# A change to a kernel

A Trainium2 kernel in raw Bass. Each change is traced through the code before it is run; then its result is given, and at the end why.

## The inputs

From the reference program:

~~~python
D_MODEL = 2048
BATCH = 1
SEQ = 256
DEPTH = 1
CHUNK = 64
D_MIX = D_MODEL
D_LRU = D_MIX // 2
D_POOL = D_MIX - D_LRU
LRU_HEADS = 16
LRU_HEAD_DIM = D_LRU // LRU_HEADS
CONV_WIDTH = 4
LRU_C = 8.0
POOL_WINDOWS = (2, 4, 8, 16)
POOL_GROUPS = len(POOL_WINDOWS)
POOL_GROUP_DIM = D_POOL // POOL_GROUPS
D_FF = ((8 * D_MODEL + 3 * 256 - 1) // (3 * 256)) * 256
N_MOD = 6
EPS = 1e-6
N_HEADS_MLA = 8
Q_LORA_RANK = 512
KV_LORA_RANK = 512
QK_NOPE_DIM = 128
QK_ROPE_DIM = 64
QK_HEAD_DIM = QK_NOPE_DIM + QK_ROPE_DIM
V_HEAD_DIM = 128
MLA_WIDTH = N_HEADS_MLA * V_HEAD_DIM
N_HEADS_SB = 8
SB_HEAD_DIM = 128
SB_WIDTH = N_HEADS_SB * SB_HEAD_DIM
D_FF_2 = -(-8 * D_MODEL // (3 * 256)) * 256
D_IN = Q_LORA_RANK + KV_LORA_RANK + QK_ROPE_DIM + 3 * SB_WIDTH + 2 * D_MODEL
Q_BLOCK = 128
ROPE_THETA = 10000.0
_drawn_inputs = setup_inputs
def setup_inputs(seed=0):
    out = dict(first_inputs(seed))
    for name, value in second_inputs(seed + 1).items():
        if name != "x":
            out[name + "_2"] = value
    return out
def setup_inputs(seed=0):
    import zlib
    import numpy as np
    out = dict(_drawn_inputs(seed))
    spreads = {}
    factors = {'g_norm_mix': 3.612,
     'b_conv': 4.468,
     'b_rg_a': 8.0,
     'b_rg_i': 8.0,
     'ls_pool': 2.705,
     'g_norm_ffn': 3.661,
     'g_norm1_2': 7.178,
     'g_norm2_2': 4.204,
     'g_q_latent_2': 8.0,
     'g_kv_latent_2': 8.0,
     'g_q_head_2': 8.0,
     'g_k_head_2': 8.0}
    for name, (base, spread) in spreads.items():
        noise = np.random.default_rng([zlib.crc32(name.encode()), seed]).standard_normal(out[name].shape)
        drawn = base * np.exp(spread * noise) if base else spread * noise
        out[name] = __import__('jax').numpy.asarray(drawn.astype(out[name].dtype))
    for name, factor in factors.items():
        out[name] = (out[name] * factor).astype(out[name].dtype)
    return out
~~~

## The kernel

This version passes the check below. Parts that the changes do not touch are left out, as marked.

~~~python
import numpy as np
from contextlib import ExitStack
import concourse.bass as bass
from concourse import mybir
F32 = mybir.dt.float32
F32R = mybir.dt.float32r
I32 = mybir.dt.int32
ALU = mybir.AluOpType
ACT = mybir.ActivationFunctionType
AX_X = mybir.AxisListType.X
T = 256
D = 2048
P = 128
KT = D // P
D_FF = 5632
# ... lines 16 to 18 left out
COLS = 512
ADA_COLS = 1024
NF = D_FF // COLS
# ... lines 22 to 35 left out
ND = NF - 1
# ... lines 37 to 45 left out
def native_before(s):
    return sum(max(0, min(s, last) - first) for first, last in NATIVE)
# ... lines 48 to 66 left out
POOL_LO = (2 * U_FFN2 + 64, 2 * U_FFN2 + 64 + 24 * (NF - 5))
def on_pool(s):
    return POOL_LO[0] <= s < POOL_LO[1] and (s - POOL_LO[0]) % 3 == 2
# ... lines 70 to 80 left out
class Count:
    def __init__(self):
        self.at, self.start, self.per, self.turn = 0, 0, 0, None
    def enter(self, turn, per):
        self.start, self.per, self.turn = self.at, per, turn
    def leave(self, turns):
        assert self.at - self.start == self.per, (self.at - self.start, self.per)
        self.at, self.per = self.start + self.per * turns, 0
    def value(self, more=0, times=1, over=1):
        n = (self.at + more) // over * times
        if not self.per:
            return n
        assert self.per % over == 0
        return self.turn * (self.per // over * times) + n
class Counts:
    def __init__(self):
        self.unit, self.sub = Count(), Count()
        self.A, self.B, self.C = Count(), Count(), Count()
        self.ada, self.ada_group = Count(), Count()
        self.gate, self.hid = Count(), Count()
        self.quad, self.chain = Count(), Count()
        self.lows, self.pool_lows = Count(), Count()
        self.all = dict(unit=self.unit, sub=self.sub, A=self.A, B=self.B, C=self.C, ada=self.ada,
                        ada_group=self.ada_group, gate=self.gate, hid=self.hid, quad=self.quad, chain=self.chain,
                        lows=self.lows, pool_lows=self.pool_lows)
    def enter(self, turn, **per):
        for name, count in self.all.items():
            count.enter(turn, per.get(name, 0))
    def leave(self, turns):
        for count in self.all.values():
            count.leave(turns)
# ... lines 112 to 118 left out
def build(nc, x, c_rows, positions, rows_src, weights, ada_w, base_const, att_const, rg_a, rg_i, w_pool, out):
    w_in, w_out, w_gate, w_up, w_down, w_in2, w_uq, w_ukv, w_pa, w_pb, w_out2, w_ffin2, w_ffout2 = weights
    with ExitStack() as ctx:
# ... lines 122 to 146 left out
        YF = place("YF", [P, KT, T])
        RAW = [place(f"RAW{i}", [P, 4, COLS]) for i in range(4)]
        WHI = [place(f"WHI{i}", [P, 2, COLS], F32R) for i in range(2)]
        WLO = [place(f"WLO{i}", [P, 2, COLS], F32R) for i in range(2)]
        WHI.append(WHI2)
        WLO.append(WLO2)
# ... lines 153 to 189 left out
        BAND = [yf[:, WIDE * n:WIDE * (n + 1)] for n in range(5)]
        LEFT, RIGHT = ([yf[:, 5 * WIDE + 272 * n + at:5 * WIDE + 272 * n + at + w] for n in range(4)]
                       for at, w in ((0, 144), (144, 128)))
        POOLED = [YF[:, 12:16, :], R[:, 16:20, :]]
        FT = [tiles(48 + 2 * n, 2).rearrange("p (a b) -> p a b", a=4) for n in range(4)]
        GT_ROW, GF_ROW = tiles(24, 8), tiles(32, 8)
        TMP = tiles(40, 4).rearrange("p (a b) -> p a b", a=2)
        JUNK = [tiles(44, 2), tiles(46, 2)]
        GAINED = [tiles(56 + 4 * n, 4).rearrange("p (a b) -> p a b", a=2) for n in range(2)]
        SS, RS, MS = SM[:, 32:48], SM[:, 48:52], SM[:, 52:56]
        RS1, TOTAL = SM[:, 48:50], SM[:, 56:58]
        SUM8 = SM[:, 16:24]
        TINY = SM[:, 63:64]
        SUMS = SS.rearrange("p (g t n) -> p g t n", g=2, t=2)
        chunk = lambda t, n: t[:, :, n * 512:(n + 1) * 512]
        row = lambda t, n: t[:, n * 512:(n + 1) * 512].rearrange("p (a b) -> p a b", a=1).to_broadcast([P, 2, 512])
        KR = lambda hp, a: 28 + 2 * (hp % 2) + a
        gf_at = COL["g_norm_final"]
        gf_row = next(src for block_at, r, n, c0, c1, src in rows_src if (block_at * P + r, n) == (gf_at, KT))\
            .rearrange("(o r) n -> o (r n)", o=1)
# ... lines 210 to 216 stand in the diff
        ada_op, ada_red, ada_bias = sem("ada_op"), sem("ada_red"), sem("ada_bias")
        yf_quad, h_hi, h_quad = sem("yf_quad"), sem("h_hi"), sem("h_quad")
        xhat, x_turned, xt_in, mc_done = sem("xhat"), sem("x_turned"), sem("xt_in"), sem("mc_done")
        ft_in, h_tb, x_half = sem("ft_in"), sem("h_tb"), sem("x_half")
        ft_two, h_two = sem("ft_two"), sem("h_two")
        act_chain, dve_chain, pool_chain = sem("act_chain"), sem("dve_chain"), sem("pool_chain")
        mix_w, base_in, c_in, con_in, pos_in, rows_in, x_rows = (
            sem(n) for n in ("mix_w", "base_in", "c_in", "con_in", "pos_in", "rows_in", "x_rows"))
        c_t, prm_t, prm_ready, praw_zero, cact = (
            sem(n) for n in ("c_t", "prm_t", "prm_ready", "praw_zero", "cact"))
        sq_ready, ms_ready, rt_ready = (sem(n) for n in ("sq_ready", "ms_ready", "rt_ready"))
        x_step, x_gained, gf_in = sem("x_step"), sem("x_gained"), sem("gf_in")
        row_mm, row_ev, row_out, gt_row = sem("row_mm"), sem("row_ev"), sem("row_out"), sem("gt_row")
        gate_done, up_done, hid_t, hid_hi, hid_lo = (
            sem(n) for n in ("gate_done", "up_done", "hid_t", "hid_hi", "hid_lo"))
        conv_step, lam_done, c8_done, rg_mm, rg_sig, a_done, tanh_done, gelu_done, m2_done, root_done = (
            sem(n) for n in ("conv_step", "lam_done", "c8_done", "rg_mm", "rg_sig", "a_done", "tanh_done",
                             "gelu_done", "m2_done", "root_done"))
        conv_first, ix_done = sem("conv_first"), sem("ix_done")
        bands, pooled_mm, pooled, pool_mm, pool_ev = (
            sem(n) for n in ("bands", "pooled_mm", "pooled", "pool_mm", "pool_ev"))
        lat_sq, lat_ss, lat_ms, lat_rt, lat_ev, ang_done, trig_done = (
            sem(n) for n in ("lat_sq", "lat_ss", "lat_ms", "lat_rt", "lat_ev", "ang_done", "trig_done"))
        lat_folded, hd_folded = sem("lat_folded"), sem("hd_folded")
        z_mm, z_dve, z_act, sp_done, u_mm, w_dve, a_act, y_mm, y_ev = (
            sem(n) for n in ("z_mm", "z_dve", "z_act", "sp_done", "u_mm", "w_dve", "a_act", "y_mm", "y_ev"))
        hd_sq, hd_ss, hd_ms, hd_rt, rope_in, rope_swap, hd_scaled = (
            sem(n) for n in ("hd_sq", "hd_ss", "hd_ms", "hd_rt", "rope_in", "rope_swap", "hd_scaled"))
        s_mm, s_dve, p_act, p_dve, pt_mm, pt_ev, o_mm, o_ev = (
            sem(n) for n in ("s_mm", "s_dve", "p_act", "p_dve", "pt_mm", "pt_ev", "o_mm", "o_ev"))
        s_out = sem("s_out")
        tiny_set = sem("tiny_set")
        m_turned = sem("m_turned")
        ctx.enter_context(nc.allow_non_contiguous_dma("column blocks of the weights"))
        block = ctx.enter_context(nc.Block())
        @block.sync
        def _(sp):
            c = Counts()
            def slot_free():
                last = 2 * (c.unit.at - 4)
                if any(first <= last < end for first, end in NATIVE):
                    sp.wait_ge(pe_sub, last + 2)
                elif last >= 0:
# ... lines 260 to 266 stand in the diff
                slot = slot_free()
                sp.dma_start(RAW[slot][:, :, :], w[:, bass.ds(k, 4), bass.ds(col, COLS)]).then_inc(raw_in[slot], 16)
            def group(w, col, kq=4):
                for q in range(kq):
                    load(w, 4 * q, col)
            def row_to_dram(k):
                sp.wait_ge(row_ev, k + 1)
                sp.dma_start(row_dram[k:k + 1, :].rearrange("o (r n) -> (o r) n", n=P), ROW16[:, :]).then_inc(row_out, 16)
            def row_from_dram(k, freed, value):
                sp.wait_ge(freed, value)
                sp.wait_ge(row_out, 16 * (k + 1))
                sp.dma_start(GT_ROW, row_dram[k:k + 1, :].to_broadcast([P, D])).then_inc(gt_row, 16)
            def ffn(k, wg, gcol, wu, ucol, wd):
                def gate_up(i):
                    group(wg, gcol + i * COLS)
                    group(wu, ucol + i * COLS)
                def down(i):
                    for n in range(4):
                        load(wd, i * 4, n * COLS)
                gate_up(0)
                gate_up(1)
                down(0)
                if k == 3:
                    for i in range(2, NF - 2):
                        gate_up(i)
                        down(i - 1)
                else:
                    with sp.Fori(2, NF - 2) as i:
                        c.enter(i - 2, unit=12)
                        gate_up(i)
                        down(i - 1)
                    c.leave(NF - 4)
                gate_up(NF - 2)
                row_to_dram(k)
                for n in range(4):
                    load(wd, (NF - 3) * 4, n * COLS)
                    if n == 0:
                        row_from_dram(k, x_step, 4 * k)
                gate_up(NF - 1)
                for f, n in DOWN_LAST:
                    load(wd, (NF - 2 + f) * 4, n * COLS)
            sp.dma_start(BASE[:, :], base_const).then_inc(base_in, 16)
            for n, source in enumerate(c_rows):
                sp.dma_start(CRAW[16 * n:16 * n + 16, :], source).then_inc(c_in, 16)
            for tb in range(2):
                sp.dma_start(X[:, tb, :], x[tb * P:(tb + 1) * P, :]).then_inc(x_rows, 16)
            sp.wait_ge(ada_op, 4)
# ... lines 314 to 330 left out
            with sp.Fori(0, 2) as i:
                c.enter(i, unit=8)
                group(w_in2, OFF + i * 1024)
                group(w_in2, OFF + 512 + i * 1024)
            c.leave(2)
            slot = slot_free()
            dst = RAW[slot][:, :, :].rearrange("p a (b n) -> p (a b) n", n=P)
            for half in (0, 64):
                sp.dma_start(dst[:, :, half:half + 64], w_in2[:, :, 1024:1088]).then_inc(raw_in[slot], 16)
            row_to_dram(2)
            with sp.Fori(3, 7) as i:
                c.enter(i - 3, unit=8)
                group(w_in2, OFF + i * 1024)
                group(w_in2, OFF + 512 + i * 1024)
            c.leave(4)
            def heads(w, per, at, n, first, count):
                slot = slot_free()
                for k in range(4):
                    sp.dma_start(RAW[slot][:, k, :].rearrange("p (h n) -> p h n", n=n),
                                 w[:, k, :].rearrange("p (h m) -> p h m", m=per)[:, first:first + count, at:at + n])\
                        .then_inc(raw_in[slot], 16)
# ... lines 352 to 358 left out
            with sp.Fori(0, 2) as i:
                c.enter(i, unit=4)
                group(w_pb, i * 2 * COLS, 2)
                group(w_pb, i * 2 * COLS + COLS, 2)
            c.leave(2)
# ... lines 364 to 371 left out
            assert c.unit.at == N_UNITS
            for n in range(4):
                for tb in range(2):
                    if n < 3 or tb:
                        sp.wait_ge(x_step, 12 + n + 1)
                    else:
                        sp.wait_ge(x_half, 4)
                    sp.dma_start(out[tb * P:(tb + 1) * P, n * 512:(n + 1) * 512], X[:, tb, n * 512:(n + 1) * 512])\
                        .then_inc(s_out, 16)
            sp.wait_ge(s_out, 8 * 16)
        EXTRA = {U_KPE: 1, **{U_LAT + n: 3 for n in range(7)}}
        def landed(eng, c):
            n = c.unit.at
            extra = sum(v for u, v in EXTRA.items() if u % 4 == n % 4 and u <= n)
            eng.wait_ge(raw_in[n % 4], c.unit.value(0, times=16, over=4) + 16 * (1 + extra))
        @block.gpsimd
        def _(pool):
            c = Counts()
            def ada(layer, col):
                for k in range(KT):
                    if layer == 0:
                        slot = ada_slot(c.ada.at)
                        if slot >= 8 and ada_uses(c.ada.at) == 0:
# ... lines 395 to 397 left out
                    else:
                        slot = c.ada.at % 4
                        pool.wait_ge(ada_op, c.ada.value(-3))
                    pool.dma_start(ADA[slot], ada_w[layer][:, k, bass.ds(col, ADA_COLS)])\
                        .then_inc(ada_in[slot], 16)
                    c.ada.at += 1
            def ada_quad(q):
                for k in range(KT):
                    slot = c.ada.at % 8
                    if c.ada.at >= 8:
                        pool.wait_ge(ada_op, c.ada.value(-7))
                    pool.dma_start(ADA[slot].rearrange("p (w n) -> p w n", w=2),
                                   ada_w[0][:, k, :].rearrange("p (w n) -> p w n", w=6)[:, 0:2, q * 512:(q + 1) * 512])\
                        .then_inc(ada_in[slot], 16)
# ... lines 412 to 419 left out
            for n, w in enumerate((rg_a, rg_i)):
                dst = tiles(48 + 4 * n, 4).rearrange("p (t j) -> p t j", j=P)
                for half in range(2):
                    pool.dma_start(dst[64 * half:64 * half + 64, :, 64 * half:64 * half + 64], w[half])\
                        .then_inc(mix_w, 16)
            pool.dma_start(tiles(56, 8).rearrange("p (g n) -> p g n", n=T), w_pool).then_inc(mix_w, 16)
            for b in (4, 5, 6, 7, 8, 9, 10, 11):
                ada(0, b * ADA_COLS)
            pool.wait_ge(x_step, 4)
            pool.dma_start(GF_ROW, gf_row.to_broadcast([P, D])).then_inc(gf_in, 16)
            with pool.Fori(0, 10) as i:
                c.enter(i, ada=KT)
                ada(1, i * ADA_COLS)
            c.leave(10)
            pool.wait_ge(ada_op, c.ada.value())
            pool.dma_start(CON, att_const).then_inc(con_in, 16)
            pool.dma_start(tiles(73, 1).bitcast(I32), positions.to_broadcast([P, T])).then_inc(pos_in, 16)
            pool.wait_ge(free["B"], B_PROJ + 2)
            for g in (10, 11):
                ada(1, g * ADA_COLS)
            def lows(n):
                for s in range(n):
# ... lines 442 to 454 stand in the diff
        def _(act):
            c = Counts()
            def step(ins):
                c.chain.at += 1
                ins.then_inc(act_chain, 1)
                act.wait_ge(act_chain, c.chain.value())
            def hi(n=1):
                for _ in range(n):
                    half, slot = c.sub.at % 2, c.unit.at % 4
                    j, deep = ring(c.sub.at)
                    if half == 0:
                        landed(act, c)
                    if c.sub.at >= 26:
# ... lines 468 to 473 stand in the diff
                act.wait_ge(pe_sub, c.sub.value(-2))
                nc.scalar.activation(dst, flat(pair), func).then_inc(free[pair], 1)
            def split(waits, src=YF, first=0):
                for q, (s, v) in enumerate(waits, first):
                    act.wait_ge(s, v)
                    nc.scalar.activation(H[:, 4 * q:4 * q + 4, 0:T], src[:, 4 * q:4 * q + 4, :], ACT.Copy)\
                        .then_inc(h_hi, 1)
            def split_merged(n):
                act.wait_ge(m_turned, n + 1)
                nc.scalar.activation(H[:, 4 * MERGED[n]:4 * MERGED[n] + 4, 0:T], four("D"), ACT.Copy).then_inc(h_hi, 1)
            squared = Count()
            def squares(n, ready, value):
                act.wait_ge(ready, value)
                if squared.at:
                    act.wait_ge(sq_ready, squared.value())
                squared.at += 1
                for tb in range(2):
                    ins = nc.scalar.activation(JUNK[tb], X[:, tb, n * 512:(n + 1) * 512], ACT.Square,
                                               accum_out=SS[:, 4 * tb + n:4 * tb + n + 1])
                ins.then_inc(sq_ready, 1)
# ... lines 494 to 515 left out
            def root(k, tb):
                act.wait_ge(ms_ready, 2 * k + tb)
                nc.scalar.activation(RS[:, 2 * tb:2 * tb + 2], MS[:, 2 * tb:2 * tb + 2], ACT.Sqrt, scale=1.0 / D)\
# ... lines 519 to 521 left out
            def affine_first(q):
                act.wait_ge(mc_done, q + 1)
                for t in range(4):
                    at = 4 * q + t
                    ins = nc.scalar.activation(XT[q][:, t, :], XT[q][:, t, :], ACT.Identity, scale=MC[:, at:at + 1],
                                               bias=MOD[:, at:at + 1])
                ins.then_inc(h_hi, 1)
            def affine(k, n, shift, pairs):
# ... lines 530 to 533 left out
                for t in range(4):
                    if n in (0, 2) and t == 2:
                        ins.then_inc(ft_two, 1)
                    ins = nc.scalar.activation(FT[n % 4][:, t, :], PAIR[pairs[q % 2]][:, tb, t * P:(t + 1) * P],
                                               ACT.Identity, scale=MC[:, 4 * q + t:4 * q + t + 1],
# ... lines 539 to 561 left out
            def gate_row(k):
# ... lines 563 to 565 left out
                nc.scalar.activation(ROW16[:, :], MISC[0:KT, 0:P], ACT.Copy).then_inc(row_ev, 1)
            def win_body(tile, skip=0, before=ACT.Copy, func=ACT.Copy):
# ... lines 568 to 573 left out
                        copy_out("A", at(0), func)
            def ffn(k, skip, final=False):
                def gate():
                    act.wait_ge(pe_sub, c.sub.value(-2))
                    if c.gate.at:
                        act.wait_ge(hid_t, c.gate.value())
                    nc.scalar.activation(G, flat("A"), ACT.Silu).then_inc(gate_done, 1)
                    c.gate.at += 1
                def hidden(dst=HID):
                    act.wait_ge(hid_t, c.hid.value(1))
                    nc.scalar.activation(dst[:, :, 0:T], four("B"), ACT.Copy).then_inc(hid_hi, 1)
                    c.hid.at += 1
                def body(skip=0, subs=24, previous=True, rows=False):
                    for s in range(skip, subs):
                        hi()
                        if s == 6 and previous:
                            hidden()
                        if s == 10:
                            gate()
                        if s == 8 and rows:
                            gate_row(k)
                body(skip=skip, subs=16, previous=False)
                body()
                with act.Fori(2, NF - 2) as i:
                    c.enter(i - 2, unit=12, sub=24, hid=1, gate=1)
                    body()
                c.leave(NF - 4)
                body(rows=True)
                body(subs=16)
                for s in range(16):
                    hi()
                    if s == 0 and final:
                        root_table(1)
                    if s == 4:
                        hidden(HID_LAST)
                    if s in (9, 11) and final:
                        squares((s - 9) // 2, x_step, 4 + (s - 9) // 2 + 1)
                    if s in (10, 12) and final:
                        squares_gained((s - 10) // 2)
                    if s == 14 and final:
                        squares(2, x_step, 4 + 3)
                    if s == 15 and final:
                        squares_gained(2)
            act.wait_ge(c_t, 1)
            nc.scalar.activation(CA[:, :], MISC[:, 0:32], ACT.Silu).then_inc(cact, 1)
            for block_at, r, n, c0, c1, src in rows_src:
                if block_at == BLOCKS - 1:
                    act.wait_ge(praw_zero, 1)
                act.dma_start(PRAW[r:r + n, block_at, c0:c1], src).then_inc(rows_in, 16)
# ... lines 623 to 625 left out
            for q in range(4):
                act.wait_ge(x_turned, q + 1)
                nc.scalar.activation(XT[q], four("DC"[q % 2]), ACT.Copy).then_inc(xt_in, 1)
# ... lines 629 to 632 left out
            step(nc.scalar.activation(soft, soft, ACT.Exp, scale=-1.0))
# ... lines 634 to 636 left out
            c.unit.at, c.sub.at = 12, 24
            def conv_first_tap(t):
                nc.scalar.activation(R[:, 24 + t, :], R[:, t, :], ACT.Identity, scale=tap(3, t),
# ... lines 640 to 646 left out
            def pooled_out(n):
                act.wait_ge(pooled_mm, n + 1)
                nc.scalar.activation(POOLED[n], four("C"), ACT.Copy).then_inc(pooled, 1)
            def pool_out(n):
                for t in range(4):
                    act.wait_ge(pool_mm, 4 * n + t // 2 * 2 + 2)
                    at = COL["ls_pool"] + 4 * n + t
                    nc.scalar.activation(YF[:, 8 + 4 * n + t, :], four("C")[:, t, :], ACT.Copy, scale=PRM[:, at:at + 1])\
# ... lines 655 to 657 left out
            nc.scalar.activation(tiles(0, 4), flat("A"), ACT.Copy).then_inc(free["A"], 1)
            hi(2)
            act.wait_ge(pe_sub, 22)
            nc.scalar.activation(tiles(4, 4), flat("B"), ACT.Copy).then_inc(free["B"], 1)
# ... lines 662 to 666 left out
            for s in range(2, 24):
                hi()
                if s == 2:
                    nc.scalar.activation(tiles(16, 4), flat("C"), ACT.Copy).then_inc(free["C"], 1)
# ... lines 671 to 677 left out
                if s in (17, 18):
                    act.wait_ge(c8_done, 1)
                    act.wait_ge(rg_sig, 8)
                    for t in range(4 * (s - 17), 4 * (s - 17) + 4):
                        nc.scalar.activation(R[:, t, :], R[:, 32 + t, :], ACT.Exp, scale=SM[:, t:t + 1])\
# ... lines 683 to 687 left out
                if s in (21, 22):
                    act.wait_ge(a_done, 8)
                    for t in range(4 * (s - 21), 4 * (s - 21) + 4):
                        nc.scalar.activation(R[:, 32 + t, :], R[:, 32 + t, :], ACT.Tanh, scale=SM[:, t:t + 1])\
# ... lines 692 to 696 left out
            nc.scalar.activation(tiles(12, 4), flat("A"), ACT.Copy).then_inc(free["A"], 1)
            act.wait_ge(m2_done, 1)
            nc.scalar.activation(tiles(32, 8), tiles(48, 8), ACT.Sqrt, scale=-1.0).then_inc(root_done, 1)
# ... lines 700 to 706 left out
            c.unit.at, c.sub.at = U_FFN1, 2 * U_FFN1
# ... lines 708 to 734 left out
            for s in range(16):
# ... lines 736 to 744 left out
                if s == 8:
                    act.wait_ge(tiny_set, 1)
                    act.wait_ge(lat_ss, 1)
                    nc.scalar.activation(YF[:, 8:10, :], MISC.rearrange("p (a b) -> p a b", a=2), ACT.Ln, bias=TINY,
                                         scale=1.0 / 512).then_inc(lat_ms, 1)
                if s == 10:
                    act.wait_ge(lat_ms, 1)
                    nc.scalar.activation(YF[:, 8:10, :], YF[:, 8:10, :], ACT.Exp, scale=-0.5).then_inc(lat_rt, 1)
            hi(2)
            copy_out("B", tiles(20, 4))
            for hp in range(4):
                for s in range(16):
                    hi()
                    if s == 1 and hp == 0:
                        act.wait_ge(pe_sub, c.sub.value(-2))
                        nc.scalar.activation(KPE, PAIR["C"][:, 0, 0:T], ACT.Copy).then_inc(free["C"], 1)
# ... lines 761 to 765 left out
                    if s == 4:
                        step(nc.scalar.activation(tiles(81, 3), tiles(81, 3), ACT.Exp, scale=-1.0))
                    if s == 5:
                        nc.scalar.activation(tiles(81, 3), tiles(81, 3), ACT.Ln, bias=1.0).then_inc(z_act, 1)
                    if s == 7 and hp == 1:
                        act.wait_ge(lat_ev, 1)
                        nc.scalar.activation(HQ[:, :, 0:T], R[:, 0:4, :], ACT.Copy).then_inc(h_hi, 1)
# ... lines 773 to 781 left out
                    if s == 15:
                        act.wait_ge(y_mm, hp + 1)
                        nc.scalar.activation(yf[:, (8 + 2 * hp) * T:(10 + 2 * hp) * T], PAIR["C"][:, 0, :], ACT.Copy)\
# ... lines 785 to 795 left out
            def head_log(hp):
# ... lines 797 to 799 left out
                nc.scalar.activation(tiles(78 if hp else 73, 4), flat("CCAA"[hp]), ACT.Ln, bias=TINY, scale=1.0 / 192)\
                    .then_inc(hd_ms, 1)
            def head_exp(hp):
# ... lines 803 to 805 left out
                nc.scalar.activation(tiles(73, 4), tiles(78 if hp else 73, 4), ACT.Exp, scale=-0.5).then_inc(hd_rt, 1)
# ... lines 807 to 833 left out
            for hp in range(4):
                if hp in (0, 3):
                    hi()
                if hp == 0:
                    act.wait_ge(pe_sub, 2 * (U_LAT + 7))
                    nc.scalar.activation(tiles(LAT[6][1], 4), flat(LAT[6][0]), ACT.Copy).then_inc(free[LAT[6][0]], 1)
# ... lines 840 to 851 left out
                nc.scalar.activation(SC, PAIR["B"][:, :, 0:384], ACT.Copy).then_inc(pt_ev, 1)
# ... lines 853 to 858 left out
                nc.scalar.activation(yf[:, 2 * hp * T:(2 * hp + 2) * T], MISC, ACT.Copy).then_inc(o_ev, 1)
# ... lines 860 to 873 left out
            assert c.unit.at == N_UNITS
        @block.vector
        def _(dve):
# ... lines 877 to 881 left out
            def lo(n=1):
                for _ in range(n):
                    half, slot = c.sub.at % 2, c.unit.at % 4
                    j, _ = ring(c.sub.at)
                    if not on_pool(c.sub.at):
                        dve.wait_ge(hi_done, c.sub.value(1) - native_before(c.sub.at))
                        nc.vector.tensor_tensor(WLO[j][:, :, :], RAW[slot][:, 2 * half:2 * half + 2, :],
                                                WHI[j][:, :, :].bitcast(F32), ALU.subtract).then_inc(lo_done, 1)
                    c.sub.at += 1
                    c.unit.at += half
            def ada(kt, layer, acc=ACC):
                if layer == 0:
                    slot = ada_slot(c.ada.at)
                    dve.wait_ge(ada_in[slot], 16 * ada_uses(c.ada.at) + 16)
                else:
                    slot = c.ada.at % 4
                    dve.wait_ge(ada_in[slot], c.ada.value(4 * ada_uses(ADA_2) + 4 - ADA_2, times=16, over=4))
                scalar = CA[:, 16 * layer + kt:16 * layer + kt + 1]
                if kt == 0:
                    if c.ada_group.at:
                        dve.wait_ge(ada_red, c.ada_group.value())
                    ins = nc.vector.tensor_scalar(acc, ADA[slot], scalar, None, ALU.mult)
                else:
                    dve.wait_ge(ada_op, c.ada.value())
                    ins = nc.vector.scalar_tensor_tensor(acc, ADA[slot], scalar, acc, ALU.mult, ALU.add)
# ... lines 907 to 914 left out
            def ada_end():
                dve.wait_ge(ada_red, c.ada_group.value(1))
                if c.ada_group.at < 4:
                    q = c.ada_group.at
                    quad = lambda t: t[:, 0:32].rearrange("p (w n) -> p w n", w=2)[:, :, 4 * q:4 * q + 4]
                    nc.vector.tensor_tensor(quad(MOD), SMALL[:, 0:8].rearrange("p (w n) -> p w n", w=2), quad(PRM), ALU.add)\
# ... lines 921 to 923 left out
                at = c.ada_group.value(0, times=8)
                step(nc.vector.tensor_reduce(SUM8, flat("D").rearrange("p (a b) -> p a b", a=8), AX_X, ALU.add))
                nc.vector.tensor_tensor(MOD[:, bass.ds(at, 8)], SUM8, PRM[:, bass.ds(at, 8)], ALU.add)\
                    .then_inc(ada_bias, 1)
                c.ada_group.at += 1
            def split(n_quads=4, src=YF, first=0):
                for q in range(first, first + n_quads):
                    c.quad.at += 1
                    dve.wait_ge(h_hi, c.quad.value())
                    nc.vector.tensor_tensor(H[:, 4 * q:4 * q + 4, T:2 * T], src[:, 4 * q:4 * q + 4, :],
                                            H[:, 4 * q:4 * q + 4, 0:T].bitcast(F32), ALU.subtract).then_inc(h_quad, 1)
            def split_merged(n):
# ... lines 936 to 938 left out
                nc.vector.tensor_tensor(H[:, quad, T:2 * T], four("D"), H[:, quad, 0:T].bitcast(F32), ALU.subtract)\
                    .then_inc(h_quad, 1)
            def mean_squares(k, squares):
                dve.wait_ge(sq_ready, squares)
                step(nc.vector.tensor_reduce(RS1, SS[:, 0:8].rearrange("p (a b) -> p a b", a=2), AX_X, ALU.add))
                nc.vector.tensor_scalar(RS1, RS1, 1.0 / D, EPS, ALU.mult, ALU.add).then_inc(ms_ready, 1)
            def modulation(gain, scale, groups, more=None):
                dve.wait_ge(ada_bias, groups)
                ins = nc.vector.scalar_tensor_tensor(MC[:, :], MOD[:, scale:scale + 16], 1.0, PRM[:, gain:gain + 16],
                                                     ALU.add, ALU.mult)
# ... lines 949 to 960 left out
            def split_affine(q):
# ... lines 962 to 964 left out
                nc.vector.tensor_tensor(H[:, 4 * q:4 * q + 4, T:2 * T], XT[q],
                                        H[:, 4 * q:4 * q + 4, 0:T].bitcast(F32), ALU.subtract).then_inc(h_quad, 1)
# ... lines 967 to 969 left out
            def add_gated(k, n):
                nc.vector.tensor_tensor(chunk(X, n), TMP, chunk(X, n), ALU.add).then_inc(x_step, 1)
                dve.wait_ge(x_step, 4 * k + n + 1)
            def last_half(pair, k, tb, freed, end):
# ... lines 974 to 984 left out
                ins = nc.vector.tensor_tensor(X[:, tb, 1536:2048], TMP[:, tb, :], X[:, tb, 1536:2048], ALU.add)
# ... lines 986 to 996 left out
            def stats(k, tb, squares):
                dve.wait_ge(sq_ready, squares + tb)
                ms = MS[:, 2 * tb:2 * tb + 2]
                if k == 2:
                    step(nc.vector.tensor_reduce(ms, SUMS[:, :, tb, :], AX_X, ALU.add))
                    step(nc.vector.tensor_scalar(ms[:, 0:1], ms[:, 0:1], EPS * D, None, ALU.add))
                    ins = nc.vector.scalar_tensor_tensor(ms[:, 1:2], ms[:, 0:1], EPS, ms[:, 1:2], ALU.mult, ALU.add)
                else:
                    step(nc.vector.tensor_reduce(TOTAL[:, tb:tb + 1], SS[:, 4 * tb:4 * tb + 4], AX_X, ALU.add))
                    ins = nc.vector.tensor_scalar(ms, TOTAL[:, tb:tb + 1].to_broadcast([P, 2]), EPS * D, None, ALU.add)
# ... lines 1007 to 1014 left out
            def h_piece(k, n, first=0, end=4):
# ... lines 1016 to 1022 left out
                nc.vector.tensor_tensor(H[:, quad, T + tb * P:T + (tb + 1) * P], FT[n % 4][:, first:end, :],
                                        H[:, quad, cols].bitcast(F32), ALU.subtract)\
# ... lines 1025 to 1068 left out
            def ffn(k, a_free, c_free, skip, layers):
                def product(back=2):
                    dve.wait_ge(pe_sub, c.sub.value(-back))
                    dve.wait_ge(gate_done, c.hid.value(1))
                    nc.vector.tensor_tensor(G, flat("B"), G, ALU.mult).then_inc(up_done, 1)
                def hidden(dst=HID):
                    dve.wait_ge(hid_hi, c.hid.value(1))
                    nc.vector.tensor_tensor(dst[:, :, T:2 * T], four("B"), dst[:, :, 0:T].bitcast(F32), ALU.subtract)\
                        .then_inc(hid_lo, 1)
                    c.hid.at += 1
                def add_down(n, back=2):
                    dve.wait_ge(pe_sub, c.sub.value(-back))
                    pair = "AC"[n % 2]
                    nc.vector.tensor_tensor(chunk(yt, n), PAIR[pair][:, :, :], chunk(yt, n), ALU.add)\
# ... lines 1083 to 1086 left out
                def fold_add(n):
                    step(nc.vector.tensor_tensor(chunk(X, n), TMP, chunk(X, n), ALU.add))
# ... lines 1089 to 1101 left out
                def body(skip=0, subs=24, up=True, previous=True, layer=None):
                    for s in range(subs):
                        if s >= skip:
                            lo()
                        if s == 1 and up:
                            product(10 if previous else 2)
                        if s in (0, 2) and previous:
                            add_down(2 + s // 2, 3)
                        if s == 6 and up:
                            hidden()
                        if s in (20, 22):
                            add_down((s - 20) // 2, 3)
                        if layer is not None:
                            ada_beside(layer, s, subs)
                body(skip=skip, subs=16, up=False, previous=False)
                step(nc.vector.memset(yf, 0.0))
                body(previous=False, layer=layers[0])
                body(layer=layers[0])
                with dve.Fori(3, NF - 2) as i:
                    beside = layers[1] is not None
                    c.enter(i - 3, unit=12, sub=24, hid=1, ada=KT * beside, ada_group=1 * beside, chain=1 * beside)
                    body(layer=layers[1])
                c.leave(NF - 5)
                body(layer=layers[1])
# ... lines 1126 to 1155 left out
            def modulation_quad(q):
# ... lines 1157 to 1160 left out
                nc.vector.scalar_tensor_tensor(MC[:, at], MOD[:, 16 + 4 * q:20 + 4 * q], 1.0, PRM[:, gain:gain + 4], ALU.add,
                                               ALU.mult).then_inc(mc_done, 1)
            def window_bands():
# ... lines 1164 to 1166 left out
                for g in range(4):
                    s = 1 << g
                    step(nc.vector.tensor_tensor(BAND[g + 1][:, 16:], BAND[g][:, 16:], BAND[g][:, 16 - s:WIDE - s], ALU.add))
                for g in range(4):
                    first = BASE[:, INV + 16 * g:INV + 16 * g + 16]
                    for out_, w in ((RIGHT[g], P), (LEFT[g], 144)):
                        step(nc.vector.scalar_tensor_tensor(out_, BAND[g + 1][:, 16:16 + w], 1.0 / (2 << g),
                                                            BAND[0][:, 16:16 + w], ALU.mult, ALU.subtract))
                    step(nc.vector.tensor_tensor(LEFT[g][:, 0:16], BAND[g + 1][:, 16:32], first, ALU.mult))
                    ins = nc.vector.tensor_tensor(LEFT[g][:, 0:16], LEFT[g][:, 0:16], ident[:, 0:16], ALU.subtract)
# ... lines 1177 to 1179 left out
            for g in range(4):
                for kt in range(KT):
# ... lines 1182 to 1193 left out
                    if g == 2 and kt == 12:
                        dve.wait_ge(lam_done, 1)
                        step(nc.vector.scalar_tensor_tensor(SM[:, 0:8], PRM[:, COL["lru_lambda"]:COL["lru_lambda"] + 8],
                                                            0.0, SM[:, 8:16], ALU.min, ALU.subtract))
# ... lines 1198 to 1200 left out
            c.unit.at, c.sub.at = 12, 24
# ... lines 1202 to 1207 left out
            def convolution(t):
                dve.wait_ge(conv_first, t + 1)
                for n, j in enumerate((2, 1, 0)):
# ... lines 1211 to 1213 left out
                    nc.vector.scalar_tensor_tensor(R[:, 24 + t, s:T], R[:, t, 0:T - s], tap(j, t), R[:, 24 + t, s:T],
                                                   ALU.mult, ALU.add).then_inc(conv_step, 1)
# ... lines 1216 to 1230 left out
            nc.vector.scalar_tensor_tensor(tiles(48, 8), tiles(48, 8), 1.0, tiles(32, 8), ALU.add, ALU.mult)\
# ... lines 1232 to 1239 left out
            for t in range(8):
                ins = nc.vector.tensor_tensor_scan(R[:, 24 + t, :], R[:, t, :], R[:, 40 + t, :], 0.0, ALU.mult, ALU.add)
# ... lines 1242 to 1265 left out
            c.unit.at, c.sub.at = U_FFN1, 2 * U_FFN1
# ... lines 1267 to 1280 left out
            for s in range(16):
                lo()
                ada_beside(1, s, 16)
                if s == 6:
                    dve.wait_ge(lat_sq, 2)
                    half = YF[:, 0:8, :].rearrange("p (n h t) c -> p n h (t c)", n=2, h=2)
                    step(nc.vector.tensor_tensor(half[:, :, 0, :], half[:, :, 0, :], half[:, :, 1, :], ALU.add))
                    nc.vector.tensor_tensor(YF[:, 0:5:4, :], YF[:, 0:5:4, :], YF[:, 1:6:4, :], ALU.add)\
# ... lines 1289 to 1304 left out
            def angle(n):
# ... lines 1306 to 1312 left out
                step(nc.vector.tensor_scalar(turns, ang, float(1 / (2 * np.pi)), quarter, ALU.mult, ALU.add))
                step(nc.vector.tensor_copy(whole, turns))
                step(nc.vector.tensor_copy(turns, whole))
                step(nc.vector.scalar_tensor_tensor(r, turns, -c1, ang, ALU.mult, ALU.add))
                step(nc.vector.scalar_tensor_tensor(r, turns, -c2, r, ALU.mult, ALU.add))
                step(nc.vector.scalar_tensor_tensor(r, turns, -c3, r, ALU.mult, ALU.add))
                step(nc.vector.tensor_scalar(r, r, shift, 3.1415925, ALU.add, ALU.min))
                nc.vector.tensor_scalar(r, r, -3.1415925, None, ALU.max).then_inc(ang_done, 1)
            both = lambda at: CON[:, at:at + 384].rearrange("p (a b) -> p a b", a=1).to_broadcast([P, 2, 384])
            for hp in range(4):
                for s in range(16):
                    lo()
                    if s == 2:
# ... lines 1326 to 1328 left out
                        nc.vector.tensor_tensor(three(78), three(78), both(SB_NEG), ALU.add).then_inc(z_dve, 1)
                    if s == 6:
# ... lines 1331 to 1333 left out
                        nc.vector.scalar_tensor_tensor(tiles(84, 3), tiles(78, 3), 0.0, tiles(81, 3), ALU.max, ALU.add)\
                            .then_inc(sp_done, 1)
                    if s == 9:
                        dve.wait_ge(u_mm, hp + 1)
                        nc.vector.tensor_tensor(three(84), three(78), PS[3][:, :, 0:384], ALU.subtract)\
                            .then_inc(w_dve, 1)
                    if s == 8 and hp == 1:
                        c.quad.at += 1
                        dve.wait_ge(h_hi, c.quad.value())
                        nc.vector.tensor_tensor(HQ[:, :, T:2 * T], R[:, 0:4, :], HQ[:, :, 0:T].bitcast(F32),
                                                ALU.subtract).then_inc(h_quad, 1)
# ... lines 1345 to 1361 left out
            def fold_squares(hp):
                dve.wait_ge(hd_sq, 1 + 3 * (hp + 1))
                for nope, rope, rows in ((78, 80, slice(0, 64)), (79, 80, slice(64, P)), (81, 77, slice(0, 64)),
                                         (82, 77, slice(64, P))):
                    ins = nc.vector.tensor_tensor(R[rows, nope, :], R[rows, rope, :], R[rows, nope, :], ALU.add)
# ... lines 1367 to 1374 left out
            def rope_scaled(hp):
                dve.wait_ge(rope_swap, hp + 2)
                for n, tile in ((0, KPE), (1, R[:, 16 + hp, :])):
# ... lines 1378 to 1381 left out
                    step(nc.vector.tensor_tensor(tile, tile, R[:, 86, :], ALU.add))
# ... lines 1383 to 1405 left out
            for hp in range(4):
                dve.wait_ge(s_mm, hp + 1)
                step(nc.vector.scalar_tensor_tensor(SC, PAIR["A"][:, :, 0:384], 192 ** -0.5, both(MLA_NEG), ALU.mult,
                                                    ALU.add))
# ... lines 1410 to 1443 left out
            def merge_a_added(n):
# ... lines 1445 to 1447 left out
                nc.vector.tensor_tensor(chunk(yt, g), ga(g).rearrange("p (a b) -> p a b", a=2),
                                        tiles(48 + 4 * g, 4).rearrange("p (a b) -> p a b", a=2), ALU.add)\
# ... lines 1450 to 1466 left out
            for g in range(4):
                for s in range(8):
                    if g or s >= 4:
                        lo()
                    if g == 0 and s == 4:
                        split_merged(3)
                    if g and s == 1:
                        residual("BA"[g % 2], 2, g - 1, (A_PROJ if g % 2 else B_PROJ) + 1 + g // 3)
            modulation(COL["g_norm2_2"], mod_at(1, 4), 22)
            boundary("B", 3, B_PROJ + 2, 21)
            ffn(3, A_END, C_END, 6, (1, None))
            end = c.sub.value()
            for tb in range(2):
                last_half("C", 3, tb, C_END, end)
            assert c.unit.at == N_UNITS
        @block.tensor
        def _(pe):
            c = Counts()
            def mm(o, a, b, start, stop=False):
                return nc.tensor.matmul(o, a, b, start=start, stop=stop, skip_group_check=True)
# ... lines 1487 to 1493 stand in the diff
                    c.lows.at += 1
            def sub(pair, src, k0, first, last, kind="W", counted=True):
                (j, _), used, o = ring(c.sub.at), c.all[pair], PAIR[pair]
                low_ready()
                if first and used.at:
                    pe.wait_ge(free[pair], used.value())
                for k in range(8 if kind == "K" else 0):
                    kk, n = k0 + k, slice(k % 4 * P, (k % 4 + 1) * P)
                    mm(o[:, 0, 0:T], WHI[j][:, k // 4, n], src[:, kk, 0:T], first and k == 0)
                    mm(o[:, 0, 0:T], WHI[j][:, k // 4, n], src[:, kk, T:2 * T], False)
                    ins = mm(o[:, 0, 0:T], WLO[j][:, k // 4, n], src[:, kk, 0:T], False, last and k == 7)
                for k in range(0 if kind == "K" else 2):
                    kk, begin, end = k0 + k, first and k == 0, last and k == 1
                    if kind == "W":
                        for t in range(4):
                            dst, n = o[:, t // 2, (t % 2) * T:(t % 2 + 1) * T], slice(t * P, (t + 1) * P)
                            mm(dst, WHI[j][:, k, n], src[:, kk, 0:T], begin and t % 2 == 0)
                            mm(dst, WHI[j][:, k, n], src[:, kk, T:2 * T], False)
                            ins = mm(dst, WLO[j][:, k, n], src[:, kk, 0:T], False, end)
                    if kind == "T":
                        for tb in range(2):
                            hi_x = src[:, kk, tb * P:(tb + 1) * P]
                            lo_x = src[:, kk, T + tb * P:T + (tb + 1) * P]
                            mm(o[:, tb, :], hi_x, WHI[j][:, k, :], begin)
                            mm(o[:, tb, :], lo_x, WHI[j][:, k, :], False)
                            ins = mm(o[:, tb, :], hi_x, WLO[j][:, k, :], False, end)
# ... lines 1520 to 1522 left out
            def by_tokens(pair, src, k0, first, before=lambda tb: None, middle=lambda: None,
# ... lines 1524 to 1527 left out
                for tb in range(2):
                    before(tb)
                    for i in range(2):
# ... lines 1531 to 1536 left out
                        for k in range(2):
# ... lines 1538 to 1540 left out
                            mm(o[:, tb, :], hi_x, WHI[js[i]][:, k, :], first and i + k == 0)
                            mm(o[:, tb, :], lo_x, WHI[js[i]][:, k, :], False)
                            ins = mm(o[:, tb, :], hi_x, WLO[js[i]][:, k, :], False, not first and i + k == 2)
# ... lines 1544 to 1590 left out
            def ada_sum(acc=ACC):
                pe.wait_ge(ada_op, c.ada_group.value(1, times=KT))
# ... lines 1593 to 1598 left out
            def ada_turn(acc=ACC):
                pe.wait_ge(ada_op, c.ada_group.value(1, times=KT))
# ... lines 1601 to 1630 left out
            def row_turn(k, gate, groups):
# ... lines 1632 to 1634 left out
                nc.tensor.transpose(MISC[0:KT, 0:P], MOD[:, gate:gate + KT], ident).then_inc(row_mm, 1)
# ... lines 1636 to 1643 left out
            def raw_of(sub):
                unit = sub // 2
                pe.wait_ge(raw_in[unit % 4], 16 * (unit // 4) + 16)
                return RAW[unit % 4][:, sub % 2 * 2:sub % 2 * 2 + 2, :]
# ... lines 1648 to 1681 left out
            def ffn(k, beside, gate_at):
                def hid_turn(more=1):
                    pe.wait_ge(up_done, c.hid.value(more))
# ... lines 1685 to 1689 left out
                def gate(then={}, **more):
                    group("A", kind="T", counted=False, then=then, **more)
                    c.gate.at += 1
                def up(**more):
                    if c.gate.at > 1:
                        pe.wait_ge(hid_lo, c.gate.value(-1))
                    group("B", kind="T", counted=False, **more)
                def down(ada_after=None, then=lambda n: {}):
                    pe.wait_ge(hid_lo, c.hid.value(1))
                    pe.wait_ge(gate_done, c.gate.value())
# ... lines 1700 to 1702 left out
                    c.hid.at += 1
                previous = {3: hid_turn}
                gate(turned=(k, "DC"))
                up()
                gate(previous)
                up()
                down(ada_after=0)
                gate(previous)
                up()
                down(ada_after=0)
                with pe.Fori(3, NF - 2) as i:
                    pooled_lows = 8 if k == 3 else 0
                    c.enter(i - 3, sub=24, A=2, C=2, hid=1, gate=1, ada_group=1 * beside, lows=24 - pooled_lows,
                            pool_lows=pooled_lows)
                    gate(previous)
                    up()
                    down(ada_after=0 if beside else None)
                c.leave(NF - 5)
                gate({3: hid_turn, 5: lambda: row_turn(k, gate_at, c.ada_group.value())})
# ... lines 1722 to 1724 left out
                gate(previous)
                up()
                pe.wait_ge(gate_done, c.gate.value())
                for at, (f, n) in enumerate(DOWN_LAST):
                    if at in (0, 2):
                        pe.wait_ge(hid_lo, c.hid.value(1 + f))
# ... lines 1731 to 1738 left out
                c.hid.at += 2
# ... lines 1740 to 1992 left out
    for at in (0, 2 * P):
# ... lines 1994 to 2002 left out
~~~

## The check

Each version is built for the chip and then run in the instruction-level simulator with its race detector on. The run must end, and the outputs must be finite and agree with the reference within bounds. A version can fail by a data race, a semaphore race, a deadlock, NaN or inf, wrong values, a read of memory that it has not written, or a refusal by the build. The simulator fills memory that was never written with NaN and refuses most reads of bytes that still belong to an earlier tile.

## Change 1, to the kernel above

~~~diff
--- before.py
+++ after.py
@@ -210,7 +210,7 @@
         sem = lambda n: ctx.enter_context(nc.semaphore(n))
         raw_in = [sem(f"raw_in{i}") for i in range(4)]
         hi_done, lo_done, pe_sub = sem("hi_done"), sem("lo_done"), sem("pe_sub")
-        lo_pool = sem("lo_pool")
+        lo_pool, neg_done = sem("lo_pool"), sem("neg_done")
         pe_tb = sem("pe_tb")
         free = {p: sem(f"free_{p}") for p in "ABC"}
         ada_in = [sem(f"ada_in{i}") for i in range(16)]
@@ -260,7 +260,7 @@
                     pooled_lows = pool_before(last + 2)
                     sp.wait_ge(lo_done, c.unit.value(-3, times=2) - native_before(last) - pooled_lows)
                     if pooled_lows:
-                        sp.wait_ge(lo_pool, pooled_lows)
+                        sp.wait_ge(lo_pool, 16 * pooled_lows)
                 c.unit.at += 1
                 return (c.unit.at - 1) % 4
             def load(w, k, col):
@@ -442,13 +442,14 @@
                     if on_pool(c.sub.at):
                         half, slot = c.sub.at % 2, c.sub.at // 2 % 4
                         j, _ = ring(c.sub.at)
-                        pool.wait_ge(hi_done, c.sub.value(1) - native_before(c.sub.at))
-                        pool.tensor_tensor(WLO[j][:, :, :], RAW[slot][:, 2 * half:2 * half + 2, :],
-                                           WHI[j][:, :, :].bitcast(F32), ALU.subtract).then_inc(lo_pool, 1)
+                        pool.wait_ge(neg_done, c.pool_lows.value(1))
+                        pool.dma_start(WLO[j][:, :, :], RAW[slot][:, 2 * half:2 * half + 2, :], accum_op=ALU.add)\
+                            .then_inc(lo_pool, 16)
+                        c.pool_lows.at += 1
                     c.sub.at += 1
             c.sub.at = 2 * U_FFN2 + 64
             with pool.Fori(3, NF - 2) as i:
-                c.enter(i - 3, sub=24)
+                c.enter(i - 3, sub=24, pool_lows=8)
                 lows(24)
             c.leave(NF - 5)
         @block.scalar
@@ -468,6 +469,9 @@
                         act.wait_ge(pe_sub, c.sub.value(1 - deep))
                     nc.scalar.activation(WHI[j][:, :, :], RAW[slot][:, 2 * half:2 * half + 2, :], ACT.Copy)\
                         .then_inc(hi_done, 1)
+                    if on_pool(c.sub.at):
+                        nc.scalar.activation(WLO[j][:, :, :], RAW[slot][:, 2 * half:2 * half + 2, :], ACT.Copy, scale=-1.0)\
+                            .then_inc(neg_done, 1)
                     c.sub.at += 1
                     c.unit.at += half
             def copy_out(pair, dst, func=ACT.Copy):
@@ -1487,7 +1491,7 @@
             def low_ready(more=0):
                 at = c.sub.at + more
                 if on_pool(at):
-                    pe.wait_ge(lo_pool, c.pool_lows.value(1))
+                    pe.wait_ge(lo_pool, c.pool_lows.value(1, times=16))
                     c.pool_lows.at += 1
                 else:
                     pe.wait_ge(lo_done, c.lows.value(1))
~~~

### Trace

1. The diff, hunk by hunk.
- Hunk 1 adds the semaphore `neg_done`.
- Hunk 2, SP's `slot_free`: the wait on `lo_pool` becomes `16 * pooled_lows`.
- Hunk 3, Pool's `lows`: the subtract into `WLO[j]` becomes a `dma_start` from RAW into `WLO[j]` with `accum_op=ALU.add`. It follows a wait on `neg_done`, adds 16 to `lo_pool`, and is counted by `c.pool_lows`, 8 per turn.
- Hunk 4, the scalar engine's `hi`: under `if on_pool(c.sub.at)` a second activation writes `WLO[j]` = -RAW and adds 1 to `neg_done`.
- Hunk 5, PE's `low_ready`: the wait becomes `value(1, times=16)`.

2. Arithmetic of the new scheme. WHI and WLO are both F32R, so the activation with `scale=-1.0` should leave -hi in WLO. Adding RAW then gives raw - hi, the quantity the subtract made. The scheme computes the right value if both instructions run, each in its place.

3. Legality of the DMA. RAW is F32 and WLO is F32R. The Trainium skill's DMA page says that a float32r destination always casts, and that cast and accumulate each need the software generator, which is GpSimd. The DMA is issued by Pool, and both operands are SBUF [P, 2, 512] slices. Whether one DMA may do both at once the Trainium skill does not say, so a small chance of refusal stays open.

4. Pool's counts. POOL_LO runs from 2*U_FFN2 + 64 over 24 * (NF - 5) subs. With NF = 5632/512 = 11 that is 144 subs, so the end is 2*U_FFN2 + 208. Every third sub is pooled, which makes 48 in all. Pool sets `c.sub.at = 2 * U_FFN2 + 64` and loops `pool.Fori(3, NF - 2)`, i = 3..8, six trips of 24 subs with 8 DMAs each. In trip 0 the offsets within the body are 2, 5, 8, ..., 23. The waits are `neg_done` >= 1..8 in the first trip, 25..32 at turn 3, and 41..48 in the last. `lo_pool` then reaches 16*48 = 768.

5. PE's counts. Before its loop PE does gate and up (16 subs), then two rounds of gate, up and down (24 each): 64 subs. Its `Fori(3, NF - 2)` therefore opens at offset 64, as Pool's does. The value is turn * 128 + 16 * (at + 1), so the first wait is 16, the last of the first trip 128, and the last of all 768. These agree with the DMA increments. SP unrolls k == 3 in Python (`for i in range(2, NF - 2)`), so its `pooled_lows` is a constant and 16 times it matches too.

6. Could two DMAs in flight share `lo_pool`, so that 16*n is met by parts of two? The Trainium skill's DMA page warns of exactly this. If the negations were issued, the one for sub s+3 would stand behind `act.wait_ge(pe_sub, c.sub.value(1 - deep))`, which is s + 4 - deep. The printed WHI list holds three buffers; with deep at most 3 the wait is at least s + 1. PE would have finished sub s, and so passed its full `lo_pool` wait, before the next DMA could be released. The lines of `ring` are left out, but on a three-deep ring only one DMA is in flight. The same wait protects the old bytes of `WLO[j]` from the new activation.

7. Is the negation issued at the subs where Pool waits for it? `on_pool(c.sub.at)` is a Python test, evaluated once while the body is traced; inside a `Fori`, `c.sub.at` holds the numbers of the first trip only. So the offset at which the scalar engine's loop opens decides.

8. The scalar engine's `ffn`: `body(skip=skip, subs=16, previous=False)` brings the offset to 16, counting the subs that are skipped there because they were done earlier. `body()` brings it to 40. Then comes `with act.Fori(2, NF - 2) as i: c.enter(i - 2, unit=12, sub=24, ...)`. It starts at i = 2, not 3. Its traced subs are offsets 40..63, repeated for i = 2..8, seven trips, and `c.leave(NF - 4)` puts the offset at 40 + 24*7 = 208. The remaining bodies are 24 + 16 + 16 = 56, and 208 + 56 = 264 = 11 * 24, the total of this FFN, so the offsets are consistent.

9. Apply the test. At 40..63, `POOL_LO[0] <= s` asks for at least 64 and is false for all 24 subs. No negation is put in the loop body, so no trip runs one, including the trips i = 3..8 that cover 64..207. After the loop, s starts at 208 and `s < POOL_LO[1]` is false; everything before the loop is below 64. No `hi` call on the printed path therefore traces the activation that increments `neg_done`, and the diff shows no other incrementer.

10. What follows at run time. Pool reaches its loop and stops at `pool.wait_ge(neg_done, c.pool_lows.value(1))`, value 1, with `neg_done` at 0. No DMA is issued, so `lo_pool` stays 0. PE's loop opens at offset 64; subs 64 and 65 take the `lo_done` branch, and sub 66 waits for `lo_pool` >= 16. PE stops there. The scalar engine then stops on `pe_sub` within the ring's depth, DVE on `hi_done`, and SP on slots. Nothing can release Pool.

11. Could something fail earlier than the stall? The old `pool.wait_ge(hi_done, ...)` is gone, but Pool never passes its new wait, so it makes no unordered access to RAW or WLO. Because PE never passes sub 66, it does not read a stale WLO either. The counter asserts hold: Pool's `pool_lows=8` matches eight increments per trip, and `hi` advances no new counter.

12. Weighing. The stall is certain on every schedule: the increment stands in a body traced at 40..63 while the wait expects 48 of them from offset 64 on. The one rival is a refusal of the casting, accumulating DMA at build time, which nothing printed shows. The forecast is a hang in the second FFN, with Pool waiting for `neg_done` and PE for `lo_pool`.

Verdict before the run: it deadlocks (chance of passing: 3 in 100).

### Result

The version deadlocked.

~~~text
DeadlockException: Deadlock detected!
simulate(): machine quiescent with 32 timeline(s) still parked — deadlock:
  core 0 I-14957: parked on SemWait { wait: SyncWait { sync_type: semaphore, id: 107, ant_name: Some("lo_pool"), wait_mode: sem_ge_reg, wait_value: None, wait_reg: Some("PE_tmp_14954") }, receive_overhead_ns: 29 }
  core 0 I-1663: parked on SemWait { wait: SyncWait { sync_type: semaphore, id: 108, ant_name: Some("neg_done"), wait_mode: sem_ge_reg, wait_value: None, wait_reg: Some("Pool_tmp_1660") }, receive_overhead_ns: 8 }
  core 0 I-3424: parked on SemWait { wait: SyncWait { sync_type: semaphore, id: 106, ant_name: Some("pe_sub"), wait_mode: sem_ge_reg, wait_value: None, wait_reg: Some("Activation_tmp_3421") }, receive_overhead_ns: 8 }
  core 0 I-6596: parked on SemWait {
~~~

## Trying a fix

Steps 7 to 10 found it. Pool is parked on `neg_done` and PE on `lo_pool`, because `act.Fori(2, NF - 2)` is traced at offsets 40 to 63; Activation's `pe_sub` wait follows. Peeling trip 2 makes the scalar loop open at offset 64. The message is cut at I-6596.

~~~diff
--- before.py
+++ after.py
@@ -599,8 +599,9 @@
                 body(skip=skip, subs=16, previous=False)
                 body()
-                with act.Fori(2, NF - 2) as i:
-                    c.enter(i - 2, unit=12, sub=24, hid=1, gate=1)
+                body()
+                with act.Fori(3, NF - 2) as i:
+                    c.enter(i - 3, unit=12, sub=24, hid=1, gate=1)
                     body()
-                c.leave(NF - 4)
+                c.leave(NF - 5)
                 body(rows=True)
                 body(subs=16)
~~~

Offsets 64 to 87 now trace eight negations, and six trips give the 48 that Pool awaits. Unit, sub, gate and hid totals are unchanged. Activation's in-order negation also covers the WHI write for PE, and PE's `lo_pool` wait separates successive DMAs. The DMA has now been built but never run: a cast to F32R of RAW before the addition would lose the low part. The left-out `ring` is likely three deep here. Chance of passing: 77 in 100.

The patched version passed the check.

The pass confirms that the scalar engine's loop was the fault. The try's doubt about the cast did not come true in the simulator as wrong values: the outputs stayed within bounds. The three-deep `ring` remains a guess at left-out lines, and the patched version was not run on a chip. The patch cures the fault and gives up nothing of the change. The printed DVE, PE and Pool loops already open at 3, so none needs mending.

## Why change 1 failed

The rule comes from the code: a Python test on a counter inside a runtime loop is decided once, with the counter's first-trip numbers, and holds for every trip. Before the change the early loop start was harmless, because `hi` had no `on_pool` branch and its instructions were the same in every trip. A chip would stall too (not run), since the program holds no increment.

The trace in hindsight. The forecast was right, and by the real cause. Steps 7 to 9 decided it, and they hold. Recounted: 48 pooled subs, final `lo_pool` 768, 264 subs in all.

Step 3's doubt about a build refusal was settled when the failing version reached simulation. The DMA was first issued in the patched version, which passed the simulator's check; its behaviour on a chip is not shown. Step 6 rested on the left-out `ring`. In step 10 the parking of DVE and SP is likely; the printed part of the message does not reach them.

To carry over. When an instruction is added under a Python test on a counter inside a runtime loop, work out the counter's first-trip range on that engine and compare it with the range on which the waiting engine's loop was traced.
